# A change to a kernel

A Trainium2 kernel in raw Bass. Each change is traced through the code before it is run; then its result is given, and at the end why.

## The inputs

From the reference program:

~~~python
D_MODEL = 1024
BATCH = 1
SEQ = 256
DEPTH = 2
CHUNK = 64
Q_BLOCK = 128
EPS = 1e-6
ML_HEADS = 4
ML_HD = 256
ML_W = ML_HEADS * ML_HD
ML_CONV = 4
GLA_HEADS = 4
GLA_DK = 64
GLA_DV = 128
GLA_WK = GLA_HEADS * GLA_DK
GLA_W = GLA_HEADS * GLA_DV
GLA_RANK = 16
GLA_TAU = 16.0
DSA_HEADS = 4
DSA_HD = 128
DSA_W = DSA_HEADS * DSA_HD
IDX_HEADS = 8
IDX_DIM = 64
TOPK_MAX = 256
REL_BUCKETS = 32
REL_MAX_DIST = 128
D_MIX = ML_W + GLA_W + DSA_W
COLUMN_LAYOUT = (
    ('ml_q', ML_W), ('ml_k', ML_W), ('ml_v', ML_W), ('ml_o', ML_W), ('ml_z', ML_W),
    ('ml_i', ML_HEADS), ('ml_f', ML_HEADS),
    ('gla_q', GLA_WK), ('gla_k', GLA_WK), ('gla_v', GLA_W), ('gla_a', GLA_RANK), ('gla_r', GLA_W),
    ('dsa_q', DSA_W), ('dsa_k', DSA_W), ('dsa_v', DSA_W), ('dsa_z', DSA_W),
    ('idx_q', IDX_HEADS * IDX_DIM), ('idx_k', IDX_DIM), ('idx_w', IDX_HEADS),
)
N_IN = sum(width for _, width in COLUMN_LAYOUT)
DEPTH_2 = 1
D_FF = 2816
A_HEADS = 8
A_HEAD_DIM = 64
def setup_inputs(seed=0):
    out = dict(first_inputs(seed))
    for name, value in second_inputs(seed + 1).items():
        if name != "x":
            out[name + "_2"] = value
    return out
def setup_inputs(seed=0):
    import zlib
    import numpy as np
    out = dict(_drawn_inputs(seed))
    spreads = {}
    factors = {'ml_conv_b': 6.504,
     'ml_b_i': 64.0,
     'ml_norm_g': 4.247,
     'gla_b_a': 8.0,
     'gla_norm_g': 6.184,
     'dsa_q_g': 8.0,
     'dsa_k_g': 8.0,
     'rel_bias': 3.843,
     'ffn1_norm_2': 3.202,
     'mix_norm_2': 3.166,
     'gmlp_ln_g_2': 8.0,
     'gmlp_ln_b_2': 51.002,
     'gmlp_b_s_2': 4.285,
     'b_gate_2': 8.0,
     'ffn2_norm_2': 3.488}
    for name, (base, spread) in spreads.items():
        noise = np.random.default_rng([zlib.crc32(name.encode()), seed]).standard_normal(out[name].shape)
        drawn = base * np.exp(spread * noise) if base else spread * noise
        out[name] = jnp.asarray(drawn.astype(out[name].dtype))
    for name, factor in factors.items():
        out[name] = (out[name] * factor).astype(out[name].dtype)
    return out
~~~

## The kernel

This version passes the check below. Parts that the changes do not touch are left out, as marked.

~~~python
from contextlib import ExitStack
import numpy as np
import concourse.bass as bass
from concourse import mybir
F32 = mybir.dt.float32
F32R = mybir.dt.float32r
I32 = mybir.dt.int32
ALU = mybir.AluOpType
ACT = mybir.ActivationFunctionType
AX_X = mybir.AxisListType.X
P = 128
D = 1024
T = 256
KT = D // P
LAYERS = 2
# ... lines 16 to 50 left out
LEVELS = 8
C_ID, C_ONE, C_TRI = 0, P, 2 * P
C_LEV = 3 * P
C_SEL = C_LEV + (LEVELS - 1) * P
C_CAUS = C_SEL + 4 * P
C_END = C_CAUS + 3 * P
# ... lines 57 to 59 left out
V_CW, V_CB, V_GB, V_BI, V_BF, V_WA = 22, 86, 102, 104, 105, 106
V_END = V_WA + 256
# ... lines 62 to 67 left out
N_UPDATES = 4
# ... lines 69 to 78 left out
def build(nc, d, out):
    ctx = ExitStack()
    with ctx:
# ... lines 82 to 87 left out
        const = sb("const", [P, C_END])
        par = sb("par", [P, V_END])
# ... lines 90 to 107 left out
        lg = sb("lg", [P, 3, 512])
        lmax = sb("lmax", [P, 16])
        lsum = sb("lsum", [P, 16])
        gq = sb("gq", [P, 2, T])
        gk = sb("gk", [P, 2, T])
        gb = sb("gb", [P, 2, T])
        gs = sb("gs", [P, 3, 512])
# ... lines 115 to 117 left out
        conv = sb("conv", [P, 2, T + 3])
        ca = sb("ca", [P, 2, T])
# ... lines 120 to 126 left out
        diag = var[:, T:2 * T]
# ... lines 128 to 131 left out
        qe, ke = qke[:, 0, :, :, :], qke[:, 1, :, :, :]
        mv = qke[:, :, :, :, :].rearrange("p a b c t -> p (a b c t)").rearrange("p (s n) -> p s n", s=2)
        gat4 = gat[:, 0:1024].rearrange("p (e a n) -> p e a n", e=2, a=4)
# ... lines 135 to 141 left out
        pT = gs
        hot = emr[0:32, :, :].rearrange("p a t -> p (a t)")[:, 0:HOT]
        ps = [ctx.enter_context(nc.psum_tensor(f"ps{b}", [P, 512], F32)) for b in range(8)]
        bias_rows = nc.dram_tensor("bias_rows", [4, P, HOT], F32)
# ... lines 146 to 152 stand in the diff
        gout gout_ev gsq gssq gvar grms idx_ps idx_relu idx_used pen
        dsq dssq dvar drms dqk_in dl_ps dl dl_max dl_e dl_p dT dT_ev dpv dpv_ev
        conv_out conv_e mqk_in ms mp mnum hj hsq hssq hvar hrms
        sum_out x_new ffn_e ffn_h a_ps a_max a_e a_p a_T a_T_ev a_pv a_pv_ev
        wT_in wT_cut ln_in ge_t ge_e ge_done ln_v ln_r vln sg sg_done mo_e merged stored""".split()
        S = {n: sem(n) for n in names}
# ... lines 159 to 162 left out
        def _(sp):
            sp.dma_start(rb[:], d["rel"]).then_inc(S["rb_in"], 16)
            sp.dma_start(hot, d["hot"]).then_inc(S["rb_in"], 16)
# ... lines 166 to 176 left out
            sp.wait_ge(S["x_f"], 6 * KT)
# ... lines 178 to 180 left out
        def _(pool):
            def split(p, reg=0, per=0):
                g = p + RING
                if g % RAW:
                    pool.wait_ge(S["hi"], reg * per + (g + 1))
                    pool.tensor_tensor(ring[:, g % RING, 1, :], raw[:, g % RAW, :],
                                       ring[:, g % RING, 0, :].bitcast(F32), ALU.subtract).then_inc(lo[g % RAW], 1)
            def norm_odd(n):
                for k in range(1, KT, 2):
                    pool.wait_ge(S["x_hi"], n * KT + (k + 1))
                    pool.tensor_tensor(xs[:, k, 1, :], xn[:, k, :], xs[:, k, 0, :].bitcast(F32), ALU.subtract)\
                        .then_inc(S["xn_odd"], 1)
            pool.memset(conv[:, :, 0:3], 0.0).then_inc(S["pads"], 1)
            pool.wait_ge(S["const_in"], 16)
            for p in range(-RING, 0):
                split(p)
            with pool.Fori(0, LAYERS) as it:
# ... lines 198 to 209 left out
                def level_keys(lv):
                    pool.wait_ge(S["lev_e"], it * LEVELS + lv)
                    if lv >= 2:
                        pool.wait_ge(S["lev_ps"], it * (LEVELS + 1) + lv - 1)
# ... lines 214 to 220 left out
                def ml_square(g):
                    pool.wait_ge(S["gated"], it * GATED + (R_MO - R_GR + 4 * g + 4))
                    src = y[:, 8 + 4 * g:12 + 4 * g, :].rearrange("p a t -> p (a t)")
                    dst = mq[:, 4 * g:4 * g + 4, :].rearrange("p a t -> p (a t)")
                    pool.tensor_tensor(dst, src, src, ALU.mult).then_inc(S["hsq"], 1)
# ... lines 226 to 256 left out
            for p in range(MIX_AT + 12, FFN2_AT):
                split(p)
            ffn(FFN2_AT, 4, True)
# ... lines 260 to 266 stand in the diff
                step(act.activation(r, v, ACT.Ln))
                act.activation(r, r, ACT.Exp, scale=-0.5).then_inc(done, 1)
            def root(v, r, ready, count, done):
                act.wait_ge(ready, count)
                act.activation(r, v, ACT.Sqrt).then_inc(done, 1)
            def split(p, reg=0, per=0):
# ... lines 273 to 276 left out
                act.activation(ring[:, g % RING, 0, :], raw[:, g % RAW, :], ACT.Copy).then_inc(S["hi"], 1)
            def squares(n):
                for b in range(4):
                    act.wait_ge(S["x_new"], n * N_UPDATES + (b + 1))
# ... lines 281 to 283 left out
            def norm(n, last=False):
                root(var[:, 0:2], rms[:, 0:2], S["var0"], n + 1, S["rms0"])
                if not last:
                    for k in range(KT):
                        act.wait_ge(S["x_f"], n * KT + (k + 1))
                        act.activation(xs[:, k, 0, :], xn[:, k, :], ACT.Copy).then_inc(S["x_hi"], 1)
# ... lines 290 to 292 left out
            for h in range(4):
                act.wait_ge(S["bias_ps"], h + 1)
                act.activation(relu4[:, h, :], ps[4 + h][:, 0:HOT], ACT.Copy).then_inc(S["bias_sb"], 1)
# ... lines 296 to 303 stand in the diff
                def evacuate(r):
                    act.wait_ge(S["slots_used"], it * LAYER_SLOTS + slots_until(r))
                    src = ps[r % 4]
                    if r == 0:
                        act.activation(gate[0:4, G_I, :], src[0:4, 0:T], ACT.Identity, bias=par[0:4, V_BI:V_BI + 1])
                        act.activation(gate[0:4, G_F, :], src[32:36, 0:T], ACT.Identity, bias=par[0:4, V_BF:V_BF + 1])
                        act.activation(ga[0:16, :], src[64:80, 0:T], ACT.Copy)
                        ins = act.activation(iwr[0:8, :], src[96:104, 0:T], ACT.Copy)
                    elif r == R_IK:
                        ins = act.activation(ik[:], src[:, 0:T], ACT.Copy)
                    elif r < R_DQ:
                        ins = act.activation(iq[:, r - R_IQ, :], src[:, 0:T], ACT.Copy, scale=0.125)
                    elif r < R_GQ:
                        ins = act.activation(dqk[:, r - R_DQ, :], src[:, 0:T], ACT.Copy)
                    elif r < R_GK:
                        ins = act.activation(gq[:, r - R_GQ, :], src[:, 0:T], ACT.Copy, scale=0.125)
                    elif r < R_GV:
                        ins = act.activation(gk[:, r - R_GK, :], src[:, 0:T], ACT.Copy)
                    elif r < R_DV:
                        ins = act.activation(gv[:, r - R_GV, :], src[:, :], ACT.Copy)
                    elif r < R_MQ:
                        ins = act.activation(dv[:, r - R_DV, :], src[:, :], ACT.Copy)
                    elif r < R_MV:
# ... lines 327 to 333 stand in the diff
                            act.wait_ge(S["lev_ps"], it * (LEVELS + 1) + LEVELS + 1)
                        ins = act.activation(mv[:, m % 2, m // 2 * 512:(m // 2 + 1) * 512], src[:, :], ACT.Copy)
                    else:
# ... lines 337 to 339 left out
                        else:
                            act.wait_ge(S["mqk_in"], it * 16 + 16)
                        ins = act.activation(ex[:, m % 4, :], src[:, 0:T], ACT.Tanh, scale=0.5)
                    ins.then_inc(S["evac"], 1)
                def gate_softplus():
                    act.wait_ge(S["gatef"], it + 1)
# ... lines 346 to 351 stand in the diff
                            act.wait_ge(S["idx_used"], it * 4 + p - 1)
                        act.activation(relu[:, p % 2, e, :], ps[4 + e][:, 0:384], ACT.Relu)\
                            .then_inc(S["idx_relu"], 1)
                def forget_gate():
                    act.wait_ge(S["gl_ps"], it + 1)
                    for c in range(2):
                        ins = act.activation(gs[:, 0, c * T:(c + 1) * T], ps[7][:, c * T:(c + 1) * T],
                                             ACT.Identity, bias=par[:, V_GB + c:V_GB + c + 1])
                    ins.then_inc(S["gl_x"], 1)
                def forget_softplus():
                    act.wait_ge(S["gl_abs"], it + 1)
                    step(act.activation(gs[:, 1, :], gs[:, 1, :], ACT.Exp, scale=-1.0))
                    act.activation(gs[:, 1, :], gs[:, 1, :], ACT.Ln, bias=1.0).then_inc(S["gl_ln"], 1)
                def decay_top(h):
                    act.wait_ge(S["rows"], it * 4 + h + 1)
                    act.activation(emr[:, h, :], ps[6][:, T:2 * T], ACT.Exp, scale=-1.0).then_inc(S["emr_in"], 1)
                def decay(h):
                    act.wait_ge(S["dec_d"], it * 4 + h + 1)
                    act.activation(dec[:, h, :], dec[:, h, :], ACT.Exp, scale=-1.0).then_inc(S["dec_e"], 1)
                def level_exp(lv):
                    act.wait_ge(S["lev_d"], it * LEVELS + lv)
                    if lv >= 2:
                        act.wait_ge(S["lev_k"], it * LEVELS + lv - 1)
                    act.activation(gs[:, 2, :], gs[:, 1, :], ACT.Exp, scale=-1.0 / 16).then_inc(S["lev_e"], 1)
                def across():
                    act.wait_ge(S["lev_ps"], it * (LEVELS + 1) + LEVELS + 1)
                    for e in range(2):
                        act.activation(gax[:, e, :, :].rearrange("p a t -> p (a t)"), ps[6 + e][:, 0:T],
# ... lines 380 to 387 stand in the diff
                            .then_inc(S["bias_in"], 16)
                def dsa_exp(u):
                    act.wait_ge(S["dl_max"], it * 3 + u + 1)
                    for q in range(4 if u == 0 else 2):
                        n = P if u == 0 else T
                        c = q if u == 0 else 2 + 2 * u + q
                        ins = act.activation(lg[:, u, q * n:(q + 1) * n], lg[:, u, q * n:(q + 1) * n], ACT.Exp,
                                             bias=lmax[:, c:c + 1], accum_out=lsum[:, c:c + 1])
                    ins.then_inc(S["dl_e"], 1)
                def dsa_turned(u):
                    act.wait_ge(S["dT"], it * 3 + u + 1)
                    act.activation(pT[:, u, :], ps[4 + u % 2][:, :], ACT.Copy).then_inc(S["dT_ev"], 1)
                def dsa_out(g):
                    act.wait_ge(S["dpv"], it * 2 + g + 1)
                    act.activation(y[:, 4 + 2 * g:6 + 2 * g, :].rearrange("p a t -> p (a t)"), ps[4 + g][:, :],
                                   ACT.Copy, scale=0.5).then_inc(S["dpv_ev"], 1)
                def gla_outs():
                    act.wait_ge(S["gout"], it + 1)
                    for c in range(2):
                        act.activation(y[:, 2 * c:2 * c + 2, :].rearrange("p a t -> p (a t)"), ps[6 + c][:, :],
                                       ACT.Copy).then_inc(S["gout_ev"], 1)
                def gla_root():
                    inverse_root(it, var[:, :], rms[:, :], S["gvar"], it + 1, S["grms"])
                def silu_tanh(m):
                    act.wait_ge(S["conv_out"], it * 16 + m + 1)
                    act.activation(ex[:, m % 4, :], ca[:, m % 2, :], ACT.Tanh, scale=0.5).then_inc(S["conv_e"], 1)
                def y_tile(i):
# ... lines 415 to 417 left out
                    act.activation(ys[:, i % YS, 0, :], y[:, i, :], ACT.Copy).then_inc(S["y_hi"], 1)
                def ml_root(g):
                    inverse_root(it, var[:, 0:512], rms[:, 0:512], S["hvar"], it * 2 + g + 1, S["hrms"])
                jobs = {1: [(gate_softplus,)], 8: [(index_relu, 0)], 9: [(index_relu, 1), (forget_gate,)],
                        10: [(index_relu, 2), (forget_softplus,)], 11: [(index_relu, 3)],
                        12: [(decay_top, 0)], 13: [(decay, 0), (decay_top, 1)], 14: [(decay, 1), (decay_top, 2)],
                        15: [(decay, 2), (decay_top, 3), (dsa_root,), (load_bias,)], 16: [(decay, 3)],
                        25: [(dsa_exp, 0)],
# ... lines 426 to 432 stand in the diff
                for p in range(IN_SLOTS):
                    for r in results_at(p):
# ... lines 435 to 440 left out
                for i in range(OUT_SLOTS):
                    if i < OUT_SLOTS - 1:
                        split(IN_SLOTS + i, it, LAYER_SLOTS)
                    if i + YS < OUT_SLOTS:
                        y_tile(i + YS)
                squares(it + 1)
                split(LAYER_SLOTS - 1, it, LAYER_SLOTS)
            act.wait_ge(S["x_new"], (LAYERS + 1) * N_UPDATES)
            act.dma_start(dec[:, :, :].rearrange("p a n -> p (a n)")[:, 0:1024], d["wT"]).then_inc(S["wT_in"], 16)
            act.dma_start(qe[:, :, :, :].rearrange("p a b t -> p (a b t)"), d["ln"]).then_inc(S["ln_in"], 16)
            act.dma_start(gat4[:, 0, :, :], d["bs"]).then_inc(S["ln_in"], 16)
            def ffn(at, n, h_done, last):
                norm(n)
                def part(f, what, p, i=0, per=0, fs=0):
# ... lines 455 to 462 left out
                    if what == "up":
                        act.wait_ge(S["ffn_h"], i * fs + (h_done + f + 1))
                        act.activation(ys[:, f % 2, 0, :], ca[:, f % 2, :], ACT.Copy).then_inc(S["y_hi"], 1)
# ... lines 466 to 481 left out
            def m_evacuate(r):
# ... lines 483 to 495 left out
                else:
                    c, dst = r - 16, mq if r < 24 else dqk
                    ins = act.activation(dst[:, c % 8, :], src[:, 0:T], ACT.Tanh, scale=0.5,
                                         bias=gains2[:, U_B + c:U_B + c + 1])
                ins.then_inc(S["evac"], 1)
            def softmax_exp(h):
                act.wait_ge(S["a_max"], h + 1)
                for a, b, c in ((0, P, 2 * (h % 2)), (P, 3 * P, 2 * (h % 2) + 1)):
                    ins = act.activation(lg[:, h % 2, a:b], lg[:, h % 2, a:b], ACT.Exp,
                                         bias=lmax[:, c:c + 1], accum_out=lsum[:, c:c + 1])
                ins.then_inc(S["a_e"], 1)
            def turned(h):
# ... lines 508 to 510 left out
                act.activation(pml[:, h % 2, :], ps[7][:, 0:384], ACT.Copy).then_inc(S["a_T_ev"], 1)
            def attended(pr):
                act.wait_ge(S["a_pv"], 2 * pr + 2)
                act.activation(y[:, 4 + pr, :], ps[6][:, 0:T], ACT.Copy)\
                    .then_inc(S["a_pv_ev"], 1)
            def gelu_tanh(c):
                act.wait_ge(S["ge_t"], c + 1)
                act.activation(gs[:, c % 2, :], gs[:, c % 2, :], ACT.Tanh, scale=GELU_B).then_inc(S["ge_e"], 1)
# ... lines 519 to 534 left out
            for k in range(8):
                act.wait_ge(*((S["a_pv_ev"], 4) if k < 4 else (S["sg_done"], k - 3)))
                act.activation(xs[:, k, 0, :], y[:, (k + 4) % 8, :], ACT.Copy).then_inc(S["b_hi"], 1)
            def merged(n):
# ... lines 539 to 541 left out
                act.activation(ys[:, n % YS, 0, :], mq[:, n, :], ACT.Copy).then_inc(S["y_hi"], 1)
# ... lines 543 to 556 left out
        def _(dve):
            step = Steps(dve, S["dve_steps"])
            tt, ts, stt = dve.tensor_tensor, dve.tensor_scalar, dve.scalar_tensor_tensor
            def flat(ap):
                return ap.rearrange("p a t -> p (a t)")
# ... lines 562 to 565 left out
            def mean_square(dst, src, n, done):
                ts(dst, src, 1.0 / n, EPS, ALU.mult, ALU.add).then_inc(done, 1)
            def split(p, reg=0, per=0):
                g = p + RING
                if g % RAW == 0:
                    dve.wait_ge(S["hi"], reg * per + (g + 1))
                    tt(ring[:, g % RING, 1, :], raw[:, g % RAW, :], ring[:, g % RING, 0, :].bitcast(F32),
                       ALU.subtract).then_inc(lo[g % RAW], 1)
            def norm(n, g, col, last=False, meanwhile=None):
# ... lines 575 to 582 left out
                ts(diag[:, P:T], ident, rms[:, 1:2], None, ALU.mult).then_inc(S["diag"], 1)
                dve.wait_ge(S["spread"], n + 1)
                def split_tile(k):
                    dve.wait_ge(S["x_hi"], n * KT + (k + 1))
                    tt(xs[:, k, 1, :], xn[:, k, :], xs[:, k, 0, :].bitcast(F32), ALU.subtract)\
                        .then_inc(S["xn_ready"], 1)
                for k in range(KT):
                    stt(xn[:, k, :], x[:, k, :], g[:, col + k:col + k + 1], ps[1][:, 0:T], ALU.mult, ALU.mult)\
                        .then_inc(S["x_f"], 1)
# ... lines 592 to 595 left out
            def split_y(src, at, count):
                dve.wait_ge(S["y_hi"], count)
                tt(ys[:, at, 1, :], src, ys[:, at, 0, :].bitcast(F32), ALU.subtract).then_inc(S["y_lo"], 1)
            def update_x(n, slots, factor):
                for b in range(4):
# ... lines 601 to 604 left out
                    dst = flat(x[:, 2 * b:2 * b + 2, :])
                    ins = stt(dst, ps[4 + b][:, :], factor, dst, ALU.mult, ALU.add)
                    ins.then_inc(S["x_new"], 1)
                dve.wait_ge(S["x_new"], n * N_UPDATES + 2 * N_UPDATES)
            step(dve.memset(dqk[0:32, 0:4, 0:P], 1.0))
            dve.wait_ge(S["rb_in"], 32)
            for h in range(4):
                ts(dqk[0:32, h, 0:P], dqk[0:32, h, 0:P], rb[:, h:h + 1], None, ALU.mult).then_inc(S["bias_rb"], 1)
            dve.wait_ge(S["par2_in"], 16)
            ts(gains2[:, 0:U_GAINS], par2[:, 0:U_GAINS], -0.5, None, ALU.mult)
            step(ts(gains2[:, U_B:U_END], par2[:, U_B:U_END], 0.5, None, ALU.mult))
            dve.wait_ge(S["pads"], 1)
            dve.wait_ge(S["x_in"], 16)
            dve.sem_inc(S["x_new"], N_UPDATES)
# ... lines 619 to 624 stand in the diff
                    dve.wait_ge(S["par_in"], it * 16 + 16)
                    for a, b, factor in ((V_G, V_MG, -0.5), (V_MG, V_GG, -0.125), (V_GG, V_DQ, -0.25)):
                        ts(gains[:, a:b], par[:, a:b], factor, None, ALU.mult)
                    step(stt(gains[:, V_DK:V_DK + 1], par[:, V_DK:V_DK + 1], -0.5, par[:, V_DQ:V_DQ + 1],
# ... lines 629 to 635 left out
                def gate_scan():
# ... lines 637 to 640 left out
                    tt(gate[0:4, G_A, :], gate[0:4, G_I, :], gate[0:4, G_CUM, :], ALU.subtract).then_inc(S["arow"], 1)
# ... lines 642 to 645 left out
                    tt(gate[0:4, G_FM, :], gate[0:4, G_CUM, :], gate[0:4, G_M, :], ALU.add).then_inc(S["arow"], 1)
# ... lines 647 to 667 left out
                def forget_abs():
                    dve.wait_ge(S["gl_x"], it + 1)
                    stt(gs[:, 1, :], gs[:, 0, :], -1.0, gs[:, 0, :], ALU.mult, ALU.max).then_inc(S["gl_abs"], 1)
# ... lines 671 to 696 left out
                def dsa_factors():
# ... lines 698 to 705 left out
                    ins.then_inc(S["kdiag"], 1)
                    step(ts(qf[:, 0:8], qf[:, 0:8], -0.5 * float(P) ** -0.5, None, ALU.mult))
                def dsa_norm():
                    dve.wait_ge(S["kspread"], it + 1)
                    for c in range(2):
                        dst = flat(dqk[:, 4 + 2 * c:6 + 2 * c, :])
                        ins = stt(dst, dst, gains[:, V_DK:V_DK + 1], ps[4 + c][:, :], ALU.mult, ALU.mult)
                    ins.then_inc(S["dqk_in"], 1)
                def level_distance(lv):
                    n, half = 1 << lv, 1 << (lv - 1)
                    b = gb[:, :, :].rearrange("p c (m n) -> p c m n", n=n)
                    ref = b[:, :, :, half - 1:half].broadcast_to((P, 2, T // n, n))
                    step(tt(gs[:, 1, :].rearrange("p (c m n) -> p c m n", c=2, n=n), b, ref, ALU.subtract))
                    if lv >= 3:
                        dve.wait_ge(S["lev_ps"], it * (LEVELS + 1) + (lv - 1))
                    stt(gs[:, 1, :], gs[:, 1, :], -1.0, gs[:, 1, :], ALU.mult, ALU.max).then_inc(S["lev_d"], 1)
                def level_queries(lv):
# ... lines 723 to 740 stand in the diff
                    if lv + 2 <= LEVELS:
                        level_distance(lv + 2)
                    level_take(lv)
                def dsa_logit(u):
                    dve.wait_ge(S["bias_in"], it * 48 + 48)
# ... lines 746 to 748 left out
                    for q in range(nh):
                        at = slice(q * n, (q + 1) * n)
                        f = q if u == 0 else 4 + 2 * (u - 1) + q
                        ins = stt(lg[:, u, at], ps[4 + u % 2][:, at], qf[:, f:f + 1], biasm[:, u, at],
                                  ALU.mult, ALU.add)
# ... lines 754 to 759 left out
                    ts(lmax[:, c:c + nh], lmax[:, c:c + nh], -1.0, None, ALU.mult).then_inc(S["dl_max"], 1)
                def dsa_scale(u):
# ... lines 762 to 766 left out
                    r = lsum[:, c:c + nh].rearrange("p (h o) -> p h o", o=1).broadcast_to((P, nh, n))
                    tt(L, L, r, ALU.mult).then_inc(S["dl_p"], 1)
                def gla_mean():
                    dve.wait_ge(S["gssq"], it + 1)
                    ts(var[:, 0:512], ps[6][:, :], 1.0 / P, EPS, ALU.mult, ALU.add)
                    mean_square(var[:, 512:1024], ps[7][:, :], P, S["gvar"])
                def gla_norm():
                    dve.wait_ge(S["grms"], it + 1)
                    refine(var[:, :], rms[:, :])
                    for h in range(4):
                        ins = stt(y[:, h, :], y[:, h, :], gains[:, V_GG + h:V_GG + h + 1],
                                  rms[:, h * T:(h + 1) * T], ALU.mult, ALU.mult)
# ... lines 779 to 790 stand in the diff
                            step(ins)
                    ins.then_inc(S["conv_out"], 1)
                def conv_silu(m):
                    dve.wait_ge(S["conv_e"], it * 16 + m + 1)
                    dst = mq[:, m, :] if m < 8 else mk[:, m - 8, :]
                    stt(dst, ex[:, m % 4, :], 1.0, ca[:, m % 2, :], ALU.add, ALU.mult).then_inc(S["mqk_in"], 1)
                def ml_weight(h):
# ... lines 798 to 801 left out
                def ml_divide(h):
# ... lines 803 to 820 left out
                def output_gate(r):
# ... lines 822 to 828 left out
                    else:
                        i = r - R_GR if r < R_MO else 8 + r - R_MZ
                        step(stt(e, e, 1.0, ps[r % 4][:, 0:T], ALU.add, ALU.mult))
                        ins = tt(y[:, i, :], y[:, i, :], e, ALU.mult)
                    ins.then_inc(S["gated"], 1)
                def y_tile(i):
                    split_y(y[:, i, :], i % YS, it * OUT_SLOTS + (i + 1))
                jobs = {0: [(gate_abs,)], 2: [(gate_scan,)], 8: [(gate_columns,)],
# ... lines 837 to 840 left out
                        17: [(level_distance, 1), (dsa_norm,)],
                        18: [(top, 1)], 19: [(top, 1)],
                        20: [(top, 1)], 21: [(top, 1)], 22: [(penalty,)],
# ... lines 844 to 850 stand in the diff
                        68: [(ml_mean, 1)], 69: [(ml_norm, 1)]}
                for lv in range(LEVELS):
                    jobs.setdefault(18 + lv, []).insert(0, (level, lv))
# ... lines 854 to 871 left out
            def ffn(at, n, h_done, y_done, col, last):
                norm(n, gains2, col)
                def part(f, what, p, i=0, per=0, fs=0):
# ... lines 875 to 880 left out
                    elif what == "up":
                        dve.wait_ge(S["slots_used"], i * per + (p + 1))
                        tt(ca[:, e, :], ex[:, e, :], ps[2 * e + 1][:, 0:T], ALU.mult).then_inc(S["ffn_h"], 1)
# ... lines 884 to 901 left out
            def softmax(h):
# ... lines 903 to 908 left out
                ts(lmax[:, c:c + 2], lmax[:, c:c + 2], -1.0, None, ALU.mult).then_inc(S["a_max"], 1)
# ... lines 910 to 916 left out
            def gelu_in(c):
                dve.wait_ge(S["evac"], LAYERS * R_END + (12 if c < 2 else 16))
# ... lines 919 to 922 left out
                tt(t, t, src, ALU.mult).then_inc(S["ge_t"], 1)
# ... lines 924 to 938 left out
            def layer_norm():
# ... lines 940 to 945 left out
                for c in range(2):
# ... lines 947 to 949 left out
                    tt(gv[:, c, :], gv[:, c, :], ln[:, 512:1024], ALU.add).then_inc(S["vln"], 1)
            def spatial(pr):
                dve.wait_ge(S["sg"], pr + 1)
                src = ps[4 + pr][:, 0:T].rearrange("p (c i) -> p c i", c=2)
                b = gat4[:, 0, pr, :].rearrange("p (o i) -> p o i", o=1).broadcast_to((P, 2, P))
                dst = ca[:, pr % 2, :]
                step(tt(dst.rearrange("p (c i) -> p c i", c=2), src, b, ALU.add))
                stt(y[:, pr, :], y[:, pr, :], 0.5, dst, ALU.mult, ALU.mult).then_inc(S["sg_done"], 1)
# ... lines 958 to 969 left out
            for k in range(8):
                dve.wait_ge(S["b_hi"], k + 1)
                tt(xs[:, k, 1, :], y[:, (k + 4) % 8, :], xs[:, k, 0, :].bitcast(F32), ALU.subtract)\
                    .then_inc(S["b_lo"], 1)
            dve.wait_ge(S["evac"], LAYERS * R_END + 32)
            y_done = LAYERS * OUT_SLOTS + FFN_TILES
            def merge(n):
# ... lines 977 to 979 left out
                tt(mq[:, n, :], mq[:, n, :], dqk[:, n, :], ALU.add).then_inc(S["merged"], 1)
# ... lines 981 to 995 left out
        def _(pe):
            mm = pe.matmul
            def sum_squares(n):
# ... lines 999 to 1005 left out
                pe.wait_ge(S["diag"], n + 1)
                mm(ps[1][:, 0:T], ones, diag, start=True, stop=True).then_inc(S["spread"], 1)
# ... lines 1008 to 1037 left out
            def norm_ready(n):
                def ready(k, part):
                    if part == 0:
                        pe.wait_ge(S["x_hi"], n * KT + (k + 1))
                    else:
                        pe.wait_ge(S["xn_odd" if k % 2 else "xn_ready"], n * (KT // 2) + (k // 2 + 1))
# ... lines 1044 to 1046 left out
            pe.wait_ge(S["rb_in"], 32)
            pe.wait_ge(S["bias_rb"], 4)
            for h in range(4):
                mm(ps[4 + h][:, 0:HOT], dqk[0:32, h, 0:P], hot,
                   start=True, stop=True).then_inc(S["bias_ps"], 1)
            pe.wait_ge(S["const_in"], 16)
            with pe.Fori(0, LAYERS) as it:
# ... lines 1054 to 1060 left out
                        pe.wait_ge(S["gated"], it * GATED + r - 4 - R_GR + 1)
                    elif r >= 4:
                        evacuated(r - 4)
# ... lines 1064 to 1069 stand in the diff
                    for tt in range(2):
                        last = mm(ps[6][:, 8 + 8 * tt:16 + 8 * tt], iwr[0:8, tt * P:(tt + 1) * P],
                                  ident[0:8, 0:8], start=True, stop=True)
                    last.then_inc(S["gateT"], 1)
                def spread_rows(h):
# ... lines 1075 to 1080 left out
                    sel = const[0:4, C_SEL + h * P:C_SEL + (h + 1) * P]
                    mm(ps[6][:, 0:T], sel, gate[0:4, G_M, :], start=True, stop=True)
                    mm(ps[6][:, T:2 * T], sel, gate[0:4, G_FM, :], start=True, stop=True)\
# ... lines 1084 to 1108 left out
                def dsa_spread():
                    pe.wait_ge(S["kdiag"], it + 1)
                    for c in range(2):
                        last = mm(ps[4 + c][:, :], ones, var[:, c * 512:(c + 1) * 512], start=True, stop=True)
                    last.then_inc(S["kspread"], 1)
                def level(lv):
                    if lv:
                        pe.wait_ge(S["lev_q"], it * LEVELS + lv)
                        pe.wait_ge(S["lev_k"], it * LEVELS + lv)
                        pe.wait_ge(S["lev_ev"], it * LEVELS + lv)
# ... lines 1119 to 1122 left out
                        pe.wait_ge(S["emr_in"], it * 4 + 4)
                    for e in range(2):
# ... lines 1125 to 1136 stand in the diff
                    pe.wait_ge(S["lev_ev"], it * LEVELS + LEVELS)
                    evacuated(R_GV + 1)
                    for h in range(4):
                        pr, e = h // 2, h % 2
                        o = ps[6 + h // 2][:, h % 2 * T:(h % 2 + 1) * T]
                        v = slice(h * P, (h + 1) * P)
                        mm(o[:, 0:P], gv[:, 0, v], gat4[:, e, pr, :], start=True, stop=True)
                        mm(o[:, P:T], gv[:, 0, v], gax[:, e, pr, :], start=True, stop=False)
                        last = mm(o[:, P:T], gv[:, 1, v], gat4[:, e, 2 + pr, :], start=False, stop=True)
                    last.then_inc(S["gout"], 1)
                def gla_squares():
                    pe.wait_ge(S["gsq"], it + 1)
                    for c in range(2):
                        last = mm(ps[6 + c][:, :], ones, sqs[:, c * 512:(c + 1) * 512],
                                  start=True, stop=True)
                    last.then_inc(S["gssq"], 1)
                def dsa_logits(u):
# ... lines 1154 to 1157 left out
                    heads, n, ts = (range(4), P, slice(0, P)) if u == 0 else \
# ... lines 1159 to 1186 left out
                def ml_scores(h):
# ... lines 1188 to 1191 left out
                    pe.wait_ge(S["mqk_in"], it * 16 + 16)
# ... lines 1193 to 1199 left out
                def ml_values(h):
# ... lines 1201 to 1213 left out
                def ml_squares(g):
# ... lines 1215 to 1218 left out
                    for c in range(2):
                        last = mm(ps[7][:, :].rearrange("p (h t) -> p h t", h=2), ones, sq[:, :, c, :],
                                  start=(c == 0), stop=(c == 1))
                    last.then_inc(S["hssq"], 1)
                jobs = {7: [(gate_columns,)], 8: [(index_logits, 0)],
                        9: [(index_logits, 1), (forget_gate,)],
                        10: [(index_logits, 2)], 11: [(index_logits, 3)],
                        12: [(spread_rows, 0)], 13: [(spread_rows, 1)],
                        14: [(spread_rows, 2), (dsa_squares,)], 15: [(spread_rows, 3)], 17: [(dsa_spread,)],
# ... lines 1228 to 1234 stand in the diff
                    jobs.setdefault(18 + lv, []).insert(0, (level, lv))
                for p in range(IN_SLOTS):
# ... lines 1237 to 1253 left out
                for i in range(OUT_SLOTS):
                    arrived(IN_SLOTS + i)
                    pe.wait_ge(S["y_lo"], it * OUT_SLOTS + (i + 1))
# ... lines 1257 to 1259 left out
            def ffn(at, n, y_done):
# ... lines 1261 to 1268 left out
                pe.wait_ge(S["y_lo"], y_done + 1)
                here(at + 4)
                sum_slot(at + 4, 0, True, False)
                with pe.Fori(0, (FFN_TILES - 2) // 2) as i:
                    def arrived(slot):
                        pe.wait_ge(lo[slot % RAW], i * 2 + (slot // RAW + 1))
                    for s in range(2):
                        slot = at + 5 + 3 * s
                        pe.wait_ge(S["y_lo"], i * 2 + (y_done + s + 1))
                        gate_up(s, slot, arrived)
                        pe.wait_ge(S["y_lo"], i * 2 + (y_done + s + 2))
# ... lines 1280 to 1283 left out
                pe.wait_ge(S["y_lo"], y_done + FFN_TILES)
# ... lines 1285 to 1287 left out
            def m_evac(r):
                pe.wait_ge(S["evac"], LAYERS * R_END + r + 1)
# ... lines 1290 to 1306 left out
            def values2(h):
                m_evac(9)
                pe.wait_ge(S["a_T_ev"], h + 1)
                pr = h // 2
                if h % 2 == 0 and pr:
                    pe.wait_ge(S["a_pv_ev"], pr)
# ... lines 1313 to 1369 left out
            for k in range(KT):
                here(MIX_OUT_AT + k)
                pe.wait_ge(S["y_lo"], LAYERS * OUT_SLOTS + FFN_TILES + k + 1)
# ... lines 1373 to 1375 left out
def bucket(rel):
    half, exact = 16, 8
# ... lines 1378 to 1387 left out
    for lv in range(1, LEVELS):
# ... lines 1389 to 1425 left out
def kernel(**a):
    import concourse.bacc as bacc
    from concourse.bass_utils import run_bass_kernel_spmd
    a = {k: np.asarray(v) for k, v in a.items()}
    w = []
    for n in range(LAYERS):
# ... lines 1432 to 1437 left out
    both = in_tiles(np.concatenate([a["w_branch_attn_2"][0], a["w_branch_gmlp_2"][0]], 0))
    w += [gates, both]
    w.append(row_tiles(a["w_out_2"][0]))
# ... lines 1441 to 1447 stand in the diff
        q[:, V_MG:V_MG + 8] = columns(a["ml_norm_g"][n])
        q[:, V_GG:V_GG + 4] = columns(a["gla_norm_g"][n])
        q[:, V_DQ], q[:, V_DK] = a["dsa_q_g"][n], a["dsa_k_g"][n]
        q[:, V_CW:V_CW + 64] = a["ml_conv_w"][n].reshape(4, 16, P).transpose(2, 1, 0).reshape(P, 64)
        q[:, V_CB:V_CB + 16] = columns(a["ml_conv_b"][n])
# ... lines 1453 to 1455 left out
    par2 = np.concatenate([columns(a[k].reshape(-1)) for k in
                           ("ffn1_norm_2", "mix_norm_2", "ffn2_norm_2", "final_norm_2", "b_gate_2")], 1)
    ln = np.concatenate([a["gmlp_ln_g_2"][0], a["gmlp_ln_b_2"][0]])
    arrays = {
        "x": np.ascontiguousarray(a["x"][0].T.reshape(KT, P, T).transpose(1, 0, 2)),
# ... lines 1461 to 1472 left out
~~~

## The check

Each version is built for the chip and then run in the instruction-level simulator with its race detector on. The run must end, and the outputs must be finite and agree with the reference within bounds. A version can fail by a data race, a semaphore race, a deadlock, NaN or inf, wrong values, a read of memory that it has not written, or a refusal by the build. The simulator fills memory that was never written with NaN and refuses most reads of bytes that still belong to an earlier tile.

## Change 1, to the kernel above

~~~diff
--- before.py
+++ after.py
@@ -146,7 +146,7 @@
         ident = const[:, C_ID:C_ID + P]
         ones = const[:, C_ONE:C_ONE + P]
         tri = const[:, C_TRI:C_TRI + P]
-        names = """const_in par_in par2_in rb_in bias_rb bias_ps bias_sb bias_out bias_in pads hi y_hi y_lo x_f x_hi b_hi b_lo diag spread kdiag kspread xn_odd
+        names = """const_in par_in par2_in rb_in bias_rb bias_ps bias_sb bias_out bias_in pads hi y_hi y_lo x_f x_hi b_hi b_lo diag spread kdiag kspread xn_odd rest_in
         x_in dve_steps act_steps pool_steps slots_used evac gated
         sq ssq var0 rms0 xn_ready gatef gateln arow gateT gateT_ev rows dec_d dec_e dec_m emr_in
         gl_ps gl_x gl_abs gl_ln gl_cum lev_d lev_e lev_q lev_k lev_ps lev_ev levx_ev
@@ -260,7 +260,9 @@
         @block.scalar
         def _(act):
             step = Steps(act, S["act_steps"])
-            act.dma_start(const[:], d["const"]).then_inc(S["const_in"], 16)
+            act.dma_start(const[:, 0:C_LEV], d["const"][:, 0:C_LEV]).then_inc(S["const_in"], 16)
+            act.dma_start(par[:], d["par"][0]).then_inc(S["par_in"], 16)
+            act.dma_start(const[:, C_LEV:], d["const"][:, C_LEV:]).then_inc(S["rest_in"], 16)
             act.dma_start(par2[:], d["par2"]).then_inc(S["par2_in"], 16)
             def inverse_root(n, v, r, ready, count, done):
                 act.wait_ge(ready, count)
@@ -296,8 +298,6 @@
             act.wait_ge(S["bias_sb"], 4)
             act.dma_start(bias_rows.ap().rearrange("h p n -> p h n"), relu4).then_inc(S["bias_out"], 16)
             with act.Fori(0, LAYERS) as it:
-                act.wait_ge(S["x_new"], it * N_UPDATES + N_UPDATES)
-                act.dma_start(par[:], d["par"][it]).then_inc(S["par_in"], 16)
                 step.restart()
                 norm(it)
                 act.wait_ge(S["par_in"], it * 16 + 16)
@@ -327,7 +327,12 @@
                         m = r - R_MQ
                         if m >= 2:
                             act.wait_ge(S["conv_out"], it * 16 + m - 1)
-                        ins = act.activation(conv[:, m % 2, 3:T + 3], src[:, 0:T], ACT.Copy)
+                        act.activation(conv[:, m % 2, 3:T + 3], src[:, 0:T], ACT.Copy)
+                        if m >= 2:
+                            act.wait_ge(S["mqk_in"], it * 16 + (m - 1))
+                        ins = act.activation(ca[:, m % 2, :], src[:, 0:T], ACT.Identity,
+                                             scale=par[:, V_CW + 4 * m + 3:V_CW + 4 * m + 4],
+                                             bias=par[:, V_CB + m:V_CB + m + 1])
                     elif r < R_GR:
                         m = r - R_MV
                         if m == 0:
@@ -346,6 +351,8 @@
                     step(act.activation(gate[0:4, G_E, :], gate[0:4, G_E, :], ACT.Exp, scale=-1.0))
                     act.activation(gate[0:4, G_E, :], gate[0:4, G_E, :], ACT.Ln, bias=1.0).then_inc(S["gateln"], 1)
                 def index_relu(p):
+                    if p == 0:
+                        act.wait_ge(S["bias_out"], 16)
                     for e in range(2):
                         act.wait_ge(S["idx_ps"], it * 8 + 2 * p + e + 1)
                         if p >= 2:
@@ -380,8 +387,10 @@
                                        ACT.Copy).then_inc(S["levx_ev"], 1)
                 def dsa_root():
                     root(kf[:], qf[:], S["dvar"], it + 1, S["drms"])
+                def load_parameters():
+                    act.wait_ge(S["mqk_in"], it * 16 + 16)
+                    act.dma_start(par[:], d["par"][it + 1]).then_inc(S["par_in"], 16)
                 def load_bias():
-                    act.wait_ge(S["bias_out"], 16)
                     for u, (h0, nh, n, first) in enumerate(((0, 4, P, T - 1), (0, 2, T, P - 1), (2, 2, T, P - 1))):
                         src = bass.AP(bias_rows, h0 * P * HOT + first, [[HOT - 1, P], [P * HOT, nh], [1, n]])
                         act.dma_start(biasm[:, u, :].rearrange("p (h n) -> p h n", h=nh), src)\
@@ -426,7 +435,7 @@
                         26: [(dsa_exp, 1), (across,)], 28: [(dsa_turned, 0), (gla_outs,), (dsa_exp, 2)],
                         29: [(dsa_turned, 1)], 31: [(dsa_turned, 2), (gla_root,)],
                         33: [(dsa_out, 0)], 35: [(dsa_out, 1)],
-                        56: [(y_tile, 0)], 57: [(y_tile, 1)], 58: [(y_tile, 2)], 59: [(y_tile, 3)],
+                        50: [(load_parameters,)], 56: [(y_tile, 0)], 57: [(y_tile, 1)], 58: [(y_tile, 2)], 59: [(y_tile, 3)],
                         65: [(ml_root, 0)], 69: [(ml_root, 1)]}
                 for lv in range(1, LEVELS + 1):
                     jobs.setdefault(16 + lv, []).insert(0, (level_exp, lv))
@@ -619,6 +628,7 @@
             for p in range(-RING, 0):
                 split(p)
             dve.wait_ge(S["const_in"], 16)
+            dve.wait_ge(S["rest_in"], 16)
             with dve.Fori(0, LAYERS) as it:
                 step.restart()
                 def scale_gains():
@@ -723,18 +733,25 @@
                     if lv == LEVELS:
                         dve.wait_ge(S["lev_ps"], it * (LEVELS + 1) + LEVELS)
                     dve.wait_ge(S["lev_e"], it * LEVELS + lv)
-                    tt(flat(qe[:, lv % 2, :, :]), flat(gq[:, :, :]), gs[:, 2, :], ALU.mult).then_inc(S["lev_q"], 1)
+                    n = 1 << lv
+                    def second(ap):
+                        return ap.rearrange("p (m n) -> p m n", n=n)[:, :, n // 2:]
+                    tt(second(flat(qe[:, lv % 2, :, :])), second(flat(gq[:, :, :])), second(gs[:, 2, :]),
+                       ALU.mult).then_inc(S["lev_q"], 1)
                 def level_take(lv):
                     if lv == 0:
                         dve.wait_ge(S["lev_ps"], it * (LEVELS + 1) + 1)
+                    n, half = (1 << lv, (1 << lv) // 2) if lv else (P, 0)
                     m = ident if lv == 0 else const[:, C_LEV + (lv - 1) * P:C_LEV + lv * P]
-                    m = m.rearrange("p (o n) -> p o n", o=1).broadcast_to((P, 4, P))
+                    m = m.rearrange("p (o m n) -> p o m n", o=1, n=n)[:, :, :, half:]\
+                        .broadcast_to((P, 4, P // n, n - half))
                     for e in range(2):
-                        src = ps[6 + e][:, :].rearrange("p (a n) -> p a n", a=4)
+                        src = ps[6 + e][:, :].rearrange("p (a m n) -> p a m n", a=4, n=n)[:, :, :, half:]
+                        dst = gat4[:, e, :, :].rearrange("p a (m n) -> p a m n", n=n)[:, :, :, half:]
                         if lv == 0:
-                            ins = tt(gat4[:, e, :, :], src, m, ALU.mult)
+                            ins = tt(dst, src, m, ALU.mult)
                         else:
-                            ins = dve.copy_predicated(gat4[:, e, :, :], m.bitcast(I32), src)
+                            ins = dve.copy_predicated(dst, m.bitcast(I32), src)
                     ins.then_inc(S["lev_ev"], 1)
                 def level(lv):
                     level_queries(lv + 1)
@@ -779,12 +796,8 @@
                     step(ins)
                 def convolve(m):
                     evacuated(R_MQ + m)
-                    if m >= 2:
-                        dve.wait_ge(S["mqk_in"], it * 16 + m - 1)
                     w = par[:, V_CW + 4 * m:V_CW + 4 * m + 4]
                     dst = ca[:, m % 2, :]
-                    step(ts(dst, conv[:, m % 2, 3:T + 3], w[:, 3:4], par[:, V_CB + m:V_CB + m + 1],
-                            ALU.mult, ALU.add))
                     for j in range(3):
                         ins = stt(dst, conv[:, m % 2, j:j + T], w[:, j:j + 1], dst, ALU.mult, ALU.add)
                         if j < 2:
@@ -844,7 +857,7 @@
                         24: [(dsa_logit, 0)], 25: [(dsa_logit, 1)], 26: [(dsa_scale, 0)],
                         27: [(dsa_scale, 1), (dsa_logit, 2)], 29: [(dsa_scale, 2)],
                         30: [(gla_mean,)], 32: [(gla_norm,)],
-                        43: [(ml_weight, 0)], 44: [(ml_weight, 1)], 46: [(ml_divide, 0)],
+                        44: [(ml_weight, 0)], 45: [(ml_weight, 1)], 46: [(ml_divide, 0)],
                         47: [(ml_weight, 2), (ml_divide, 1)], 49: [(ml_weight, 3)], 51: [(ml_divide, 2)],
                         53: [(ml_divide, 3)], 56: [(y_tile, 0)], 57: [(y_tile, 1)], 58: [(y_tile, 2)],
                         59: [(y_tile, 3)], 64: [(ml_mean, 0)], 65: [(ml_norm, 0)],
@@ -1064,6 +1077,7 @@
                 def gate_columns():
                     pe.wait_ge(S["arow"], it * 3 + 1)
                     pe.wait_ge(S["bias_sb"], 4)
+                    pe.wait_ge(S["rest_in"], 16)
                     for tt in range(2):
                         mm(ps[6][:, 4 * tt:4 * tt + 4], gate[0:4, G_A, tt * P:(tt + 1) * P],
                            ident[0:4, 0:4], start=True, stop=True)
@@ -1125,12 +1139,14 @@
                         rows = slice(64 * e, 64 * e + 64)
                         for tt in range(2) if lv < LEVELS else (0,):
                             for pr in range(2):
+                                second = (lambda ap: ap.rearrange("p (m n) -> p m n", n=1 << lv)
+                                          [:, :, (1 << lv) // 2:]) if 0 < lv < LEVELS else (lambda ap: ap)
                                 kk = ke[rows, lv % 2, pr, :] if lv else gk[rows, pr, :]
                                 qq = qe[rows, lv % 2, pr, :] if lv else gq[rows, pr, :]
                                 keys = slice(tt * P, (tt + 1) * P)
                                 queries = keys if lv < LEVELS else slice(P, T)
-                                last = mm(ps[6 + e][:, (2 * tt + pr) * P:(2 * tt + pr + 1) * P],
-                                          kk[:, keys], qq[:, queries], start=True, stop=True)
+                                last = mm(second(ps[6 + e][:, (2 * tt + pr) * P:(2 * tt + pr + 1) * P]),
+                                          kk[:, keys], second(qq[:, queries]), start=True, stop=True)
                     last.then_inc(S["lev_ps"], 1)
                 def gla_out():
                     pe.wait_ge(S["levx_ev"], it * 2 + 2)
@@ -1228,7 +1244,7 @@
                         24: [(dsa_logits, 0)], 25: [(dsa_logits, 1)], 27: [(dsa_logits, 2)],
                         28: [(dsa_turn, 0), (gla_out,)], 29: [(dsa_turn, 1)], 30: [(gla_squares,)],
                         31: [(dsa_turn, 2)], 32: [(dsa_values, 0)], 34: [(dsa_values, 1)],
-                        43: [(ml_scores, 0)], 44: [(ml_scores, 1)], 46: [(ml_values, 0)],
+                        44: [(ml_scores, 0)], 45: [(ml_scores, 1)], 46: [(ml_values, 0)],
                         47: [(ml_scores, 2), (ml_values, 1)], 49: [(ml_scores, 3)], 51: [(ml_values, 2)],
                         53: [(ml_values, 3)], 64: [(ml_squares, 0)], 68: [(ml_squares, 1)]}
                 for lv in range(LEVELS + 1):
@@ -1441,7 +1457,7 @@
     w += ffn_weights(a["ffn2_w_gate_2"][0], a["ffn2_w_up_2"][0], a["ffn2_w_down_2"][0])
     w = np.ascontiguousarray(np.concatenate(w, 0))
     assert w.shape[0] == TOTAL_SLOTS, w.shape
-    par = np.zeros((LAYERS, P, V_END), np.float32)
+    par = np.zeros((LAYERS + 1, P, V_END), np.float32)
     for n in range(LAYERS):
         q = par[n]
         q[:, V_G:V_G + 8] = columns(a["norm_g"][n])
~~~

### Trace

1. Hunks in order.
 - Names: adds semaphore `rest_in`.
 - ACT preamble: `const` is loaded in two parts, split at `C_LEV`; `par` layer 0 is loaded there, on `par_in`.
 - ACT loop head: the `x_new` wait and the `par` load are removed.
 - `evacuate` for R_MQ: also writes `ca[:, m % 2, :]`, with a wait on `mqk_in`.
 - `index_relu(0)` waits `bias_out`; `load_bias` loses that wait. `load_parameters` is added at slot 50.
 - DVE waits `rest_in`. `level_queries` and, from level 1 on, `level_take` work on second halves only.
 - `convolve` loses its first operation and its `mqk_in` wait.
 - `ml_weight`/`ml_scores` 0 and 1 move from 43, 44 to 44, 45.
 - PE `gate_columns` waits `rest_in`; PE `level` uses second halves in banks 6 and 7.
 - Host `par` gets LAYERS + 1 = 3 rows.

2. The const split. C_LEV = 384, so `const_in` covers identity, ones and `tri` (columns 0 to 383). Level masks, selectors and causal masks come under `rest_in`. Could PE read a selector too early? `sel` is read in `spread_rows` at slots 12 to 15; PE passed `wait_ge(S["rest_in"], 16)` in `gate_columns` at slot 7. Norm sums and spread use `ones`, below 384, and the bias matmuls use `dqk` and `hot`. DVE waits for both before its loop. Each semaphore receives one increment of 16, so no partial count can mislead. Pool waits only `const_in`; its hidden lines are not printed, and no printed Pool line touches `const`.

3. `par_in` counts. Preamble: 16 from `d["par"][0]`. Trip 0 waits `it * 16 + 16` = 16. `load_parameters` in trip 0 loads row 1 and brings 32; trip 1 waits 32. Trip 1 loads row 2, which exists as zeros, and brings 48, for which no printed line waits. Could two DMAs in flight fill one count? The Trainium skill warns of that for DMAs sharing a semaphore. The second is issued only after ACT has passed its own `par_in` wait of this trip, so the first has landed in full.

4. Does the row-1 load overwrite bytes still read in trip 0? Readers of `par`: `scale_gains` on DVE, early, before the convolutions; V_BI and V_BF in ACT `evacuate(0)`; V_GB in `forget_gate`; V_WA presumably on PE, finished by `gl_ps`, which ACT waited for; V_CW on DVE and V_CW/V_CB on ACT. ACT waits `mqk_in` = it*16+16, so `conv_silu(15)` is complete. That follows `convolve(15)`, which followed `evac` of R_MQ+15. DVE is a FIFO queue, so its older reads lie before. Later norms scale by `gains`, a copy. The last load, in trip 1, targets `par`, while the tail uses `gains2`. The overwrite question closes on `act.wait_ge(S["mqk_in"], it * 16 + 16)`.

5. `bias_out`. If `relu4` shares bytes with `relu`, `index_relu(0)` must not write before the bias DMA has read them. The new wait stands before its first write, at slot 8. `load_bias` runs at slot 15 on the same sequencer, after that wait, so the DRAM rows are complete. Ordered both ways.

6. `ca` written by ACT. m = 0, trip 0: no printed earlier user in the loop. m = 2: slot 0 of `ca` was read by `silu_tanh(0)` on ACT and `conv_silu(0)` on DVE; the wait is `mqk_in` >= 1, which is `conv_silu(0)`. m = 15: wait 14, that is `conv_silu(13)`, same buffer. Trip 1, m = 0: the last reader is `conv_silu(14)`, count 15, and ACT had waited for 16. Then `evac` is incremented by the second activation, after the `conv` write; ACT is FIFO, and both writes and both PSUM reads precede `evac`. `convolve` waits `evacuated(R_MQ + m)` before touching either. The value is w3*x + b, the same term as the removed one.

7. Can that new wait deadlock? `evacuate(m)` needs `conv_silu(m-2)`, which needs `silu_tanh(m-2)` on ACT itself. The removed DVE wait shows `conv_silu(m-2)` came before `convolve(m)` on DVE, so DVE needs nothing of m for it. ACT's placement of `silu_tanh` is in left-out lines 435 to 440; if it followed `evacuate(m)`, there would be a cycle. Only two `ca` buffers exist and ACT already had to see `convolve(m-2)` done before `evacuate(m)`, so a one-result lag is the natural order; the printed lines show no cycle. The remaining doubt sits here.

8. Operands of the new activation: Identity with `[P,1]` scale and bias from SBUF, PSUM input, SBUF output. The Trainium skill's ScalarE page allows pointer scale and bias, computing func(scale*in + bias). The form is legal.

9. Level queries. lv = 1: n = 2, odd columns of the flattened 512. lv = 7: n = 128, columns 64..127 of each block. lv = 8: n = 256, columns 128..255 and 384..511. PE at lv = 8 takes `slice(P, T)` of each pair, exactly those; at lv = 1 it takes odd columns of each 128, at lv = 7 columns 64..127. Does PE read an unwritten first half? The PE slices equal the DVE slices at each level. Level 0 uses `gq` whole.

10. PE output. At lv = 1 the out shape is (P, 64, 1) and the moving shape (64 rows, 64, 1); at lv = 7 both have (1, 64) free. All four chunks stay inside one 2 KiB bank. Each matmul has start=True and none accumulates, so clearing the bank's bits costs nothing already written; the PSUM page says only bits are cleared. Strides slow it, no more.

11. `level_take`. lv = 0: n = 128, half = 0, shapes (P, 4, 1, 128); this initialises `gat4` wholly. lv = 3: n = 8, half = 4, shapes (P, 4, 16, 4) for mask, source and destination. lv = 7: (P, 4, 1, 64). The source columns are those just written. Is a wanted entry lost? `level_distance` takes `ref` at half-1, so keys are in the first half and queries, the columns, in the second; entries in first-half columns belong to no level mask. The mask builder is left out, but `level_queries` fixes that orientation. Three free dims at most, one PSUM input: legal. The wait on `lev_ps` before non-zero levels is untouched, and PE still waits `lev_ev` before overwriting banks 6 and 7.

12. Score slots. PE and DVE both shift by one: scores 0 at 44, 1 at 45, values 0 at 46, scores 2 at 47. Two heads remain in flight before values 0, as before. `mqk_in` = 16 depends on results earlier than 44, so waiting later closes no loop.

13. Weighing. Nothing printed yields a certain fault. The riskiest new access is ACT's write of `ca[:, m % 2, :]`, closed by `act.wait_ge(S["mqk_in"], it * 16 + (m - 1))`; what is left is a cycle should hidden lines place `silu_tanh` late, or a Pool read of the late constants. The version is expected to pass.

Verdict before the run: it passes the check (chance of passing: 80 in 100).

### Result

The version passed the check.

## Why change 1 passed

A near version failed with a data race:

~~~text
RaceCondition: Single-core race (core 0)
WRITE(lg) without proper synchronization with prior op READ(lg) that updates bias_out to 16, but this WRITE only waited on bias_out >= 0. The prior op is SDMA packets on HWDGE queue of Activation (qActDynamicHW) engines 0,1,2,3,4,5,6,7,8,9,10,11,12,13,14,15 (#4 on engine 0).
Prior Instruction I-674 : ACT DMACopy wait:S[bias_sb]>=4 out=[dt.float32@bias_rows_set:[[384, 128], [49152, 4], [1, 384]]] in=[dt.float32@lg_set:[[1536, 128], [384, 4], [1, 384]]] queue=qActDynamicHW mode=Copy oob_is_err=True cce_op=AluOpType.bypass single_packet=False ant_dge_precooked=True  update:S[bias_out]+=16
[cut]
~~~

From that version to this one:

~~~diff
--- before.py
+++ after.py
@@ -352,4 +352,6 @@
                     act.activation(gate[0:4, G_E, :], gate[0:4, G_E, :], ACT.Ln, bias=1.0).then_inc(S["gateln"], 1)
                 def index_relu(p):
+                    if p == 0:
+                        act.wait_ge(S["bias_out"], 16)
                     for e in range(2):
                         act.wait_ge(S["idx_ps"], it * 8 + 2 * p + e + 1)
@@ -390,5 +392,4 @@
                     act.dma_start(par[:], d["par"][it + 1]).then_inc(S["par_in"], 16)
                 def load_bias():
-                    act.wait_ge(S["bias_out"], 16)
                     for u, (h0, nh, n, first) in enumerate(((0, 4, P, T - 1), (0, 2, T, P - 1), (2, 2, T, P - 1))):
                         src = bass.AP(bias_rows, h0 * P * HOT + first, [[HOT - 1, P], [P * HOT, nh], [1, n]])
~~~

The place most easily broken is the staging buffer of the bias rows. The ACT preamble issues `act.dma_start(bias_rows.ap().rearrange("h p n -> p h n"), relu4).then_inc(S["bias_out"], 16)`. The message shows that this DMA reads the tensor `lg`, 1536 elements per partition, so `relu4` lies over `lg`. The first later write named is a write to `lg`; the message does not print that instruction, but it is likely the Relu activation in `index_relu(0)`, whose `relu` buffer would share those bytes.

In the near version the only wait on `bias_out` stood in `load_bias`, a job of slot 15, while `index_relu(0)` runs at slot 8. The write had "only waited on bias_out >= 0". Here `index_relu` has `if p == 0: act.wait_ge(S["bias_out"], 16)` before its first activation, so the DMA has finished reading. `load_bias`, later on the same sequencer, is covered by that same wait for its reads of `bias_rows`.

The rule comes from the message and from the Trainium skill's page on DMA: of the counts on its semaphore, only the full increment of 16 says that a DMA is complete; issue from the same engine does not order later compute writes behind it. The simulator pass settles this for the checker.

On a chip. No chip run of this version is shown, and a pass in the simulator leaves that open.

The trace in hindsight. Step 5 decided it: it set the new wait before the first write at slot 8 and before `load_bias` at 15. It rested on a guess, "If `relu4` shares bytes with `relu`"; the message confirms that the DMA reads `lg`, and the alias lines are left out.

In step 12, "PE and DVE both shift by one" is about the scores of heads 0 and 1, as the slots listed after it show; those of heads 2 and 3 stay at 47 and 49.

Steps 2 (Pool), 4 (V_WA), 7 (the place of `silu_tanh`) and 11 (the mask builder) rested on left-out lines. The pass settles the cycle doubted in step 7 and Pool's use of late constants, for the simulator.

To carry over. When a wait on a DMA's completion moves, or the DMA reads a buffer that shares its bytes, check that the wait precedes the first overwrite of the DMA's source as well as the first read of its destination.
